# Attention bias read straight from its row table, with the query order reversed inside each 128-token block in projection, attention and output mixing

A Trainium2 kernel in raw Bass, reviewed for correctness before it was run.

## The reference

~~~python
import math
import jax, jax.numpy as jnp
from jax import lax
import numpy as np
D_MODEL = 1024
BATCH = 1
SEQ = 2048
DEPTH = 1
N_MIXERS = 3
D_FF = 4 * D_MODEL
RMS_EPS = 1e-6
NEG_INF = -1e30
NUM_BUCKETS = 32
REL_MAX_DISTANCE = 2048
DA_HEAD_DIM = 64
DA_HEADS = D_MODEL // (2 * DA_HEAD_DIM)
DA_Q_BLOCK = 128
LRU_WIDTH = D_MODEL
LRU_BLOCK_WIDTH = 256
LRU_BLOCKS = LRU_WIDTH // LRU_BLOCK_WIDTH
CONV_WIDTH = 4
LRU_C = 8.0
DIL_HEAD_DIM = 64
DIL_HEADS = D_MODEL // DIL_HEAD_DIM
DIL_PATTERNS = ((128, 1), (512, 4), (2048, 16))
DIL_GROUPS = len(DIL_PATTERNS)
BAND_BLOCK = 128
N_BIAS_COLS = 2 * DA_HEADS
kernel_name = 'hybrid_diffattn_rglru_dilated_adaln'
def rms_norm(x, gain):
    xf = x.astype(jnp.float32)
    y = xf * lax.rsqrt(jnp.mean(xf * xf, axis=-1, keepdims=True) + RMS_EPS)
    return (y * gain.astype(jnp.float32)).astype(x.dtype)
def modulate(h, shift, scale):
    return h * (1.0 + scale[:, None, :]) + shift[:, None, :]
def t5_bucket(dist):
    n = jnp.maximum(dist, 0)
    max_exact = NUM_BUCKETS // 2
    nf = jnp.maximum(n, max_exact).astype(jnp.float32)
    large = max_exact + (jnp.log(nf / max_exact) / math.log(REL_MAX_DISTANCE / max_exact)
                         * (NUM_BUCKETS - max_exact)).astype(jnp.int32)
    large = jnp.minimum(large, NUM_BUCKETS - 1)
    return jnp.where(n < max_exact, n, large)
def differential_attention(h, w_qkv, w_o, q_gain, k_gain, lam_q1, lam_k1, lam_q2, lam_k2,
                           sub_gain, rel_bias, lambda_init):
    B, S, _ = h.shape
    q, k, v = jnp.split(h @ w_qkv, 3, axis=-1)
    q = rms_norm(q.reshape(B, S, DA_HEADS, 2, DA_HEAD_DIM), q_gain) * (DA_HEAD_DIM ** -0.5)
    k = rms_norm(k.reshape(B, S, DA_HEADS, 2, DA_HEAD_DIM), k_gain)
    v = v.reshape(B, S, DA_HEADS, 2 * DA_HEAD_DIM)
    lam = (jnp.exp(jnp.sum(lam_q1.astype(jnp.float32) * lam_k1.astype(jnp.float32)))
           - jnp.exp(jnp.sum(lam_q2.astype(jnp.float32) * lam_k2.astype(jnp.float32)))
           + lambda_init)
    bq = min(DA_Q_BLOCK, S)
    outs = []
    for j in range(S // bq):
        q0, kv_len = j * bq, (j + 1) * bq
        s = jnp.einsum('bqhmd,bkhmd->bhmqk', q[:, q0:kv_len], k[:, :kv_len]).astype(jnp.float32)
        dist = jnp.arange(q0, kv_len)[:, None] - jnp.arange(kv_len)[None, :]
        bias = rel_bias[t5_bucket(dist)].reshape(bq, kv_len, DA_HEADS, 2).transpose(2, 3, 0, 1)
        s = jnp.where(dist >= 0, s + bias.astype(jnp.float32), NEG_INF)
        p = jax.nn.softmax(s, axis=-1)
        p = p[:, :, 0] - lam * p[:, :, 1]
        outs.append(jnp.einsum('bhqk,bkhe->bqhe', p.astype(v.dtype), v[:, :kv_len]))
    o = jnp.concatenate(outs, axis=1)
    o = rms_norm(o, sub_gain) * (1.0 - lambda_init)
    return o.reshape(B, S, D_MODEL) @ w_o
def rglru_block(h, w_in, conv_w, conv_b, w_x, b_x, w_a, b_a, a_param, w_out):
    B, S, _ = h.shape
    y, u = jnp.split(h @ w_in, 2, axis=-1)
    u_pad = jnp.pad(u, ((0, 0), (CONV_WIDTH - 1, 0), (0, 0)))
    conv = conv_b
    for tap in range(CONV_WIDTH):
        start = CONV_WIDTH - 1 - tap
        conv = conv + u_pad[:, start:start + S] * conv_w[tap]
    u = conv
    ub = u.reshape(B, S, LRU_BLOCKS, LRU_BLOCK_WIDTH)
    gate_x = jax.nn.sigmoid((jnp.einsum('bsni,nij->bsnj', ub, w_x).reshape(B, S, LRU_WIDTH) + b_x).astype(jnp.float32))
    gate_a = jax.nn.sigmoid((jnp.einsum('bsni,nij->bsnj', ub, w_a).reshape(B, S, LRU_WIDTH) + b_a).astype(jnp.float32))
    log_a = -LRU_C * gate_a * jax.nn.softplus(-a_param.astype(jnp.float32))
    a = jnp.exp(log_a)
    b = jnp.sqrt(-jnp.expm1(2.0 * log_a)) * (gate_x * u.astype(jnp.float32))
    def combine(left, right):
        a_l, b_l = left
        a_r, b_r = right
        return a_l * a_r, a_r * b_l + b_r
    _, hs = lax.associative_scan(combine, (a, b), axis=1)
    out = hs.astype(h.dtype) * jax.nn.gelu(y, approximate=True)
    return out @ w_out
def dilated_branch(q, k, v, dilation, sub_window, rel_bias):
    B, S, H, d = q.shape
    L = S // dilation
    bq = min(BAND_BLOCK, L)
    nb = -(-L // bq)
    pad = nb * bq - L
    def to_blocks(t):
        t = t.reshape(B, L, dilation, H, d)
        t = jnp.pad(t, ((0, 0), (0, pad), (0, 0), (0, 0), (0, 0)))
        t = t.reshape(B, nb, bq, dilation, H, d).transpose(1, 0, 3, 4, 2, 5)
        return t.reshape(nb, B * dilation, H, bq, d)
    def with_prev(t):
        prev = jnp.concatenate([jnp.zeros_like(t[:1]), t[:-1]], axis=0)
        return jnp.concatenate([prev, t], axis=3)
    qb = to_blocks(q)
    kb = with_prev(to_blocks(k))
    vb = with_prev(to_blocks(v))
    rel = jnp.arange(bq)[:, None] + bq - jnp.arange(2 * bq)[None, :]
    band = (rel >= 0) & (rel <= sub_window)
    bias = rel_bias[t5_bucket(rel * dilation)].transpose(2, 0, 1).astype(jnp.float32)
    in_current = jnp.arange(2 * bq) >= bq
    def block_step(args):
        j, qj, kj, vj = args
        s = jnp.einsum('nhqd,nhkd->nhqk', qj, kj).astype(jnp.float32) + bias
        mask = band & ((j > 0) | in_current)[None, :]
        s = jnp.where(mask, s, NEG_INF)
        m = jnp.max(s, axis=-1, keepdims=True)
        p = jnp.exp(s - m)
        den = jnp.sum(p, axis=-1)
        o = jnp.einsum('nhqk,nhkd->nhqd', (p / den[..., None]).astype(vj.dtype), vj).astype(jnp.float32)
        return o, m[..., 0] + jnp.log(den)
    o, lse = lax.map(block_step, (jnp.arange(nb), qb, kb, vb))
    o = o.reshape(nb, B, dilation, H, bq, d).transpose(1, 0, 4, 2, 3, 5)
    o = o.reshape(B, nb * bq, dilation, H, d)[:, :L].reshape(B, S, H, d)
    lse = lse.reshape(nb, B, dilation, H, bq).transpose(1, 0, 4, 2, 3)
    lse = lse.reshape(B, nb * bq, dilation, H)[:, :L].reshape(B, S, H)
    return o, lse
def dilated_attention(h, w_qkv, w_o, q_gain, k_gain, rel_bias):
    B, S, _ = h.shape
    o_acc, lse_acc = None, None
    for g, (window, dilation) in enumerate(DIL_PATTERNS):
        cols = w_qkv[:, g * 3 * D_MODEL:(g + 1) * 3 * D_MODEL]
        q, k, v = jnp.split(h @ cols, 3, axis=-1)
        q = rms_norm(q.reshape(B, S, DIL_HEADS, DIL_HEAD_DIM), q_gain) * (DIL_HEAD_DIM ** -0.5)
        k = rms_norm(k.reshape(B, S, DIL_HEADS, DIL_HEAD_DIM), k_gain)
        v = v.reshape(B, S, DIL_HEADS, DIL_HEAD_DIM)
        o_g, lse_g = dilated_branch(q, k, v, dilation, window // dilation, rel_bias)
        if o_acc is None:
            o_acc, lse_acc = o_g, lse_g
        else:
            lse_new = jnp.logaddexp(lse_acc, lse_g)
            o_acc = (o_acc * jnp.exp(lse_acc - lse_new)[..., None]
                     + o_g * jnp.exp(lse_g - lse_new)[..., None])
            lse_acc = lse_new
    return o_acc.astype(h.dtype).reshape(B, S, D_MODEL) @ w_o
def squared_relu_mlp(h, w1, w2):
    return jnp.square(jax.nn.relu(h @ w1)) @ w2
def setup_inputs(seed: int = 0) -> dict:
    key = jax.random.key(seed)
    ks = iter(jax.random.split(key, 40))
    n_a = len(range(0, DEPTH, N_MIXERS))
    n_b = len(range(1, DEPTH, N_MIXERS))
    n_c = len(range(2, DEPTH, N_MIXERS))
    D, W = D_MODEL, LRU_WIDTH
    def nrm(shape, scale):
        return jax.random.normal(next(ks), shape, jnp.float32) * scale
    def gain(shape):
        return 1.0 + nrm(shape, 0.05)
    inp = {}
    inp['x'] = nrm((BATCH, SEQ, D), 1.0)
    inp['c'] = nrm((BATCH, D), 1.0)
    inp['rel_bias'] = nrm((NUM_BUCKETS, N_BIAS_COLS), 0.5)
    inp['w_ada'] = nrm((DEPTH, D, 6 * D), 0.5 * D ** -0.5)
    inp['b_ada'] = nrm((DEPTH, 6 * D), 0.02)
    inp['norm_mix'] = gain((DEPTH, D))
    inp['norm_mlp'] = gain((DEPTH, D))
    inp['mlp_w1'] = nrm((DEPTH, D, D_FF), D ** -0.5)
    inp['mlp_w2'] = nrm((DEPTH, D_FF, D), D_FF ** -0.5)
    inp['da_w_qkv'] = nrm((n_a, D, 3 * D), D ** -0.5)
    inp['da_w_o'] = nrm((n_a, D, D), D ** -0.5)
    inp['da_q_gain'] = gain((n_a, DA_HEAD_DIM))
    inp['da_k_gain'] = gain((n_a, DA_HEAD_DIM))
    inp['da_lam_q1'] = nrm((n_a, DA_HEAD_DIM), 0.1)
    inp['da_lam_k1'] = nrm((n_a, DA_HEAD_DIM), 0.1)
    inp['da_lam_q2'] = nrm((n_a, DA_HEAD_DIM), 0.1)
    inp['da_lam_k2'] = nrm((n_a, DA_HEAD_DIM), 0.1)
    inp['da_sub_gain'] = gain((n_a, 2 * DA_HEAD_DIM))
    inp['lru_w_in'] = nrm((n_b, D, 2 * W), D ** -0.5)
    inp['lru_conv_w'] = nrm((n_b, CONV_WIDTH, W), CONV_WIDTH ** -0.5)
    inp['lru_conv_b'] = nrm((n_b, W), 0.02)
    inp['lru_w_x'] = nrm((n_b, LRU_BLOCKS, LRU_BLOCK_WIDTH, LRU_BLOCK_WIDTH), LRU_BLOCK_WIDTH ** -0.5)
    inp['lru_b_x'] = nrm((n_b, W), 0.02)
    inp['lru_w_a'] = nrm((n_b, LRU_BLOCKS, LRU_BLOCK_WIDTH, LRU_BLOCK_WIDTH), LRU_BLOCK_WIDTH ** -0.5)
    inp['lru_b_a'] = nrm((n_b, W), 0.02)
    a_c = jax.random.uniform(next(ks), (n_b, W), jnp.float32, minval=0.9, maxval=0.999)
    a0 = a_c ** (1.0 / LRU_C)
    inp['lru_a_param'] = jnp.log(a0) - jnp.log1p(-a0)
    inp['lru_w_out'] = nrm((n_b, W, D), W ** -0.5)
    inp['dil_w_qkv'] = nrm((n_c, D, DIL_GROUPS * 3 * D), D ** -0.5)
    inp['dil_w_o'] = nrm((n_c, D, D), D ** -0.5)
    inp['dil_q_gain'] = gain((n_c, DIL_HEAD_DIM))
    inp['dil_k_gain'] = gain((n_c, DIL_HEAD_DIM))
    return inp
def reference(x, c, rel_bias, w_ada, b_ada, norm_mix, norm_mlp, mlp_w1, mlp_w2,
              da_w_qkv, da_w_o, da_q_gain, da_k_gain, da_lam_q1, da_lam_k1, da_lam_q2, da_lam_k2, da_sub_gain,
              lru_w_in, lru_conv_w, lru_conv_b, lru_w_x, lru_b_x, lru_w_a, lru_b_a, lru_a_param, lru_w_out,
              dil_w_qkv, dil_w_o, dil_q_gain, dil_k_gain):
    mod = jnp.einsum('bd,ldk->lbk', jax.nn.silu(c), w_ada) + b_ada[:, None, :]
    for i in range(DEPTH):
        shift1, scale1, gate1, shift2, scale2, gate2 = jnp.split(mod[i], 6, axis=-1)
        h = modulate(rms_norm(x, norm_mix[i]), shift1, scale1)
        kind, slot = i % N_MIXERS, i // N_MIXERS
        if kind == 0:
            lambda_init = 0.8 - 0.6 * math.exp(-0.3 * i)
            y = differential_attention(h, da_w_qkv[slot], da_w_o[slot], da_q_gain[slot], da_k_gain[slot],
                                       da_lam_q1[slot], da_lam_k1[slot], da_lam_q2[slot], da_lam_k2[slot],
                                       da_sub_gain[slot], rel_bias, lambda_init)
        elif kind == 1:
            y = rglru_block(h, lru_w_in[slot], lru_conv_w[slot], lru_conv_b[slot], lru_w_x[slot], lru_b_x[slot],
                            lru_w_a[slot], lru_b_a[slot], lru_a_param[slot], lru_w_out[slot])
        else:
            y = dilated_attention(h, dil_w_qkv[slot], dil_w_o[slot], dil_q_gain[slot], dil_k_gain[slot], rel_bias)
        x = x + gate1[:, None, :] * y
        h = modulate(rms_norm(x, norm_mlp[i]), shift2, scale2)
        x = x + gate2[:, None, :] * squared_relu_mlp(h, mlp_w1[i], mlp_w2[i])
    return x
_drawn_inputs = setup_inputs
def setup_inputs(seed=0):
    import zlib
    import numpy as np
    out = dict(_drawn_inputs(seed))
    spreads = {}
    factors = {'norm_mix': 8.0,
     'da_q_gain': 8.0,
     'da_k_gain': 8.0,
     'da_lam_q1': 8.0,
     'da_lam_k1': 28.46,
     'da_lam_q2': 8.0,
     'da_lam_k2': 8.0,
     'da_sub_gain': 4.732,
     'norm_mlp': 3.26}
    for name, (base, spread) in spreads.items():
        noise = np.random.default_rng([zlib.crc32(name.encode()), seed]).standard_normal(out[name].shape)
        drawn = base * np.exp(spread * noise) if base else spread * noise
        out[name] = __import__('jax').numpy.asarray(drawn.astype(out[name].dtype))
    for name, factor in factors.items():
        out[name] = (out[name] * factor).astype(out[name].dtype)
    return out
~~~

## The kernel before

This version passed the check below.

Parts that the change does not touch are left out, as marked.

~~~python
import math
from contextlib import ExitStack
import concourse.bass as bass
import numpy as np
from concourse import mybir
F32 = mybir.dt.float32
F32R = mybir.dt.float32r
ALU = mybir.AluOpType
ACT = mybir.ActivationFunctionType
AX_X = mybir.AxisListType.X
P = 128
D = 1024
S = 2048
F = 4 * D
DB = D // P
TB = S // P
HD = 64
HEADS = D // (2 * HD)
BANK = 512
SUPER = S // BANK
EPS = 1e-6
LAMBDA_INIT = 0.8 - 0.6 * math.exp(-0.3 * 0)
BUCKETS = 32
REL_MAX = 2048
MASK = 1e30
DIAG = S + P
FAR = 3.0e38
def bucket_table():
    dist = S - 1 - np.arange(DIAG)
    n = np.maximum(dist, 0)
    exact = BUCKETS // 2
    nf = np.maximum(n, exact).astype(np.float32)
    steps = np.log(nf / np.float32(exact)) / np.float32(math.log(REL_MAX / exact)) * np.float32(BUCKETS - exact)
    large = np.minimum(exact + steps.astype(np.int32), BUCKETS - 1)
    bucket = np.where(n < exact, n, large)
    bucket = np.where(dist < 0, BUCKETS, bucket)
    return (np.arange(BUCKETS + 1)[:, None] == bucket[None, :]).astype(np.float32)
class Scratch:
    def __init__(self, nc):
        def dram(name, shape):
            return nc.dram_tensor(name, shape, F32, kind="Internal").ap()
        self.bias_row = dram("bias_row", (2 * HEADS, DIAG))
        self.bias_skew = dram("bias_skew", (2 * HEADS, P * (DIAG + 1)))
        self.qk_hi = dram("qk_hi", (2 * HEADS, P, S))
        self.qk_lo = dram("qk_lo", (2 * HEADS, P, S))
        self.v_hi = dram("v_hi", (HEADS, P, TB, P))
        self.v_lo = dram("v_lo", (HEADS, P, TB, P))
        self.o_t = dram("o_t", (HEADS, P, S))
        self.l_sum = dram("l_sum", (P, TB, HEADS))
        self.x1 = dram("x1", (S, D))
        self.h2_hi = dram("h2_hi", (P, DB, S))
        self.h2_lo = dram("h2_lo", (P, DB, S))
def f32(ap):
    return ap.bitcast(F32)
def settle(eng, passed):
    eng.sem_inc(passed, 1)
class Persist:
    def __init__(self, nc, ctx):
        def sb(name, shape, dt=F32):
            return ctx.enter_context(nc.sbuf_tensor(name, shape, dt))
        self.ident = sb("ident", [P, P])
        self.mod = sb("mod", [P, 6 * DB])
        self.affine = sb("affine", [P, 2, DB])
        self.neg_lambda = sb("neg_lambda", [P, 1])
        self.qk_gain = sb("qk_gain", [P, 4])
        self.sub_gain = sb("sub_gain", [P, 1])
        self.eps = sb("eps", [P, 1])
        self.passed = ctx.enter_context(nc.semaphore("passed"))
def modulate(nc, ins, keep, scr, ht_hi, ht_lo):
    ADA_N = 512
    CHUNKS = 6 * D // ADA_N
    CJ = ADA_N // P
    with ExitStack() as ctx:
        def sb(name, shape, dt=F32):
            return ctx.enter_context(nc.sbuf_tensor(name, shape, dt))
        def pb(name, shape):
            return ctx.enter_context(nc.psum_tensor(name, shape, F32))
        def sem(name):
            return ctx.enter_context(nc.semaphore(name))
        ada = sb("ada", [P, 2, DB, ADA_N])
# ... lines 81 to 93 left out
        ps_row = pb("ps_row", [2 * HEADS, BANK])
        ps_t = [pb(f"ps_t{i}", [P, BANK]) for i in range(4)]
        small_in = sem("small_in")
        ada_in = [sem(f"ada_in{i}") for i in range(2)]
        x_in = sem("x_in")
        ident_ok = sem("ident_ok")
        pool_ok = sem("pool_ok")
        silu_a = sem("silu_a")
        silu_d = sem("silu_d")
        mod_part = sem("mod_part")
        mod_ok_d = sem("mod_ok_d")
        mod_ok = sem("mod_ok")
        lam_d = sem("lam_d")
        lam_a = sem("lam_a")
        rel_ok = sem("rel_ok")
        row_mm = sem("row_mm")
        row_ok = sem("row_ok")
        row_out = sem("row_out")
        skew_out = sem("skew_out")
        x_sq = sem("x_sq")
        x_sd = sem("x_sd")
        x_ri = sem("x_ri")
        x_n = sem("x_n")
        x_t = sem("x_t")
        h_f = sem("h_f")
        h_hi = sem("h_hi")
        h_lo = sem("h_lo")
        SMALL = 17
        ada_v = ins["w_ada"][0].rearrange("(b p) n -> p b n", p=P)
        x_v = ins["x"][0].rearrange("(t p) d -> p t d", p=P)
        with nc.Block() as block:
            @block.sync
            def _(sp):
                with nc.allow_non_contiguous_dma(reason="columns of small vectors"):
                    col = lambda a: a.rearrange("(b p) -> p b", p=P)
                    loads = [(ccol[:, 0, :], col(ins["c"][0])), (bcol[:], col(ins["b_ada"][0])),
                             (ncol[:, 0, :], col(ins["norm_mix"][0])), (ncol[:, 1, :], col(ins["norm_mlp"][0])),
                             (keep.sub_gain[:], col(ins["da_sub_gain"][0]))]
                    for half in range(2):
                        at = slice(half * HD, half * HD + HD)
                        for g, name in ((0, "da_q_gain"), (1, "da_q_gain"), (2, "da_k_gain"), (3, "da_k_gain")):
                            loads.append((keep.qk_gain[at, g:g + 1], ins[name][0].rearrange("(p b) -> p b", b=1)))
                    for n, name in enumerate(("da_lam_q1", "da_lam_k1", "da_lam_q2", "da_lam_k2")):
                        loads.append((lam[:, n, :], ins[name].to_broadcast([P, HD])))
                    assert len(loads) == SMALL
                    for to, src in loads:
                        sp.dma_start(to, src).then_inc(small_in, 16)
                sp.dma_start(rel[0:BUCKETS, :], ins["rel_bias"]).then_inc(small_in, 16)
                sp.dma_start(hot[:], ins["buckets"]).then_inc(small_in, 16)
                for n in range(CHUNKS):
                    if n >= 2:
                        sp.wait_ge(mod_part, n - 1)
                    sp.dma_start(ada[:, n % 2], ada_v[:, :, n * ADA_N:(n + 1) * ADA_N]).then_inc(ada_in[n % 2], 16)
                sp.wait_ge(row_ok, -(-DIAG // BANK))
                sp.dma_start(scr.bias_row, row[:]).then_inc(row_out, 16)
                sp.wait_ge(row_out, 16)
                for m in range(2 * HEADS):
                    sp.dma_start(scr.bias_skew[m].rearrange("(p y) -> p y", p=P)[:, 0:DIAG],
                                 scr.bias_row[m:m + 1, :].to_broadcast([P, DIAG])).then_inc(skew_out, 16)
                sp.wait_ge(skew_out, 16 * 2 * HEADS)
            @block.gpsimd
            def _(pool):
                nc.gpsimd.memset(keep.ident[:], 0.0).then_inc(pool_ok, 1)
                pool.wait_ge(pool_ok, 1)
                nc.gpsimd.affine_select(out=keep.ident[:], in_=keep.ident[:], compare_op=ALU.not_equal, fill=1.0,
                                        base=0, pattern=[[-1, P]], channel_multiplier=1).then_inc(ident_ok, 1)
            @block.scalar
            def _(act):
                for t in range(4):
                    act.dma_start(xg[:, t], x_v[:, t]).then_inc(x_in, 16)
                act.wait_ge(small_in, 16 * (SMALL + 2))
                nc.scalar.activation(ccol[:, 1, :], ccol[:, 0, :], ACT.Exp, scale=-1.0).then_inc(silu_a, 1)
                act.wait_ge(lam_d, 2)
                nc.scalar.activation(lam_s[:, 2:4], lam_s[:, 0:2], ACT.Exp).then_inc(lam_a, 1)
                act.wait_ge(silu_d, 1)
                for g in range(SUPER):
                    if g:
                        for t in range(4):
                            act.wait_ge(x_t, 8 * g)
                            act.dma_start(xg[:, t], x_v[:, 4 * g + t]).then_inc(x_in, 16)
                    for t in range(4 * g, 4 * g + 4):
                        act.wait_ge(x_in, 64 * (g + 1))
                        if t:
                            act.wait_ge(x_sq, t)
                        nc.scalar.activation(sq[:], xg[:, t % 4], ACT.Square,
                                             accum_out=stat[:, 0, t:t + 1]).then_inc(x_sq, 1)
                    act.wait_ge(x_sq, 4 * g + 4)
                    nc.scalar.activation(stat[:, 1, 4 * g:4 * g + 4], stat[:, 0, 4 * g:4 * g + 4], ACT.Sqrt,
                                         bias=keep.eps[:], scale=1.0 / D).then_inc(x_sd, 1)
                    for d in range(DB):
                        n = DB * g + d
# ... lines 185 to 245 left out
            def _(pe):
                def ada_chunk(n):
                    pe.wait_ge(ada_in[n % 2], 16 * (n // 2 + 1))
                    for j in range(CJ):
                        for b in range(DB):
                            mm = nc.tensor.matmul(ps_mod[:, n * CJ + j:n * CJ + j + 1], ada[:, n % 2, b, j * P:(j + 1) * P],
                                                  ccol[:, 0, b:b + 1], start=(b == 0), stop=(b == DB - 1))
                    mm.then_inc(mod_part, 1)
                def transposes(g):
                    pe.wait_ge(x_n, 4 * g + 4)
                    for d in range(DB):
# ... lines 257 to 259 left out
                        for t in range(4):
                            mm = nc.tensor.transpose(ps_t[n % 4][:, t * P:(t + 1) * P], xg[:, t, d * P:(d + 1) * P],
                                                     keep.ident[:])
                        mm.then_inc(x_t, 1)
                pe.wait_ge(rel_ok, 1)
                pe.wait_ge(silu_d, 1)
# ... lines 266 to 279 left out
def project(nc, ins, keep, scr, ht_hi, ht_lo):
    with ExitStack() as ctx:
        def sb(name, shape, dt=F32):
            return ctx.enter_context(nc.sbuf_tensor(name, shape, dt))
        def pb(name, shape):
            return ctx.enter_context(nc.psum_tensor(name, shape, F32))
        def sem(name):
            return ctx.enter_context(nc.semaphore(name))
# ... lines 288 to 314 left out
        QK, V = 4, 2
# ... lines 316 to 320 left out
        with nc.Block() as block:
            def split_hi(act, c, first=False):
                for b in range(DB):
                    act.wait_ge(w_in[b], c * 16 + 16)
# ... lines 325 to 336 left out
            def _(sp):
                def load(c):
                    for b in range(DB):
                        sp.dma_start(w_raw[:, b], w_v[:, b, bass.ds(c * BANK, BANK)]).then_inc(w_in[b], 16)
                def load_next(c):
                    sp.wait_ge(w_hi_ok, c * DB + DB)
# ... lines 343 to 352 left out
                with sp.Fori(0, QK) as c:
                    load_next(c)
                    for t in range(TB):
                        sp.wait_ge(hi_ok, c * TB + t + 1)
                        settle(sp, keep.passed)
                        sp.dma_start(qkh[:, bass.ds(c * 4, 4), t * P:(t + 1) * P], heads(p_hi[:, t % 2])).then_inc(
                            stored[t % 2], 16)
                        sp.wait_ge(lo_ok, c * TB + t + 3)
                        settle(sp, keep.passed)
                        sp.dma_start(qkl[:, bass.ds(c * 4, 4), t * P:(t + 1) * P], heads(p_lo[:, t % 2])).then_inc(
                            stored[t % 2], 16)
                for v in range(V):
                    if v < V - 1:
                        load_next(QK + v)
                    for t in range(TB):
                        sp.wait_ge(v_hi_ok, v * TB + t + 1)
                        sp.dma_start(vh[:, 4 * v:4 * v + 4, t], heads(p_hi[:, t % 2])).then_inc(stored[t % 2], 16)
                        sp.wait_ge(ps_free, (QK + v) * TB + t + 5)
                        sp.dma_start(vl[:, 4 * v:4 * v + 4, t], heads(p_lo[:, t % 2])).then_inc(stored[t % 2], 16)
                for parity in range(2):
                    sp.wait_ge(stored[parity], 32 * (1 + (QK + V) * TB // 2))
            @block.gpsimd
            def _(pool):
                with pool.Fori(0, QK) as c:
                    for t in range(TB):
                        n = c * TB + t
                        pool.wait_ge(qt_ok, n + 3)
                        pool.wait_ge(stored[t % 2], (c * (TB // 2) + t // 2 + 1) * 32)
                        settle(pool, keep.passed)
                        nc.gpsimd.tensor_copy(p_hi[:, t % 2], qt[:, t % 2]).then_inc(hi_ok, 1)
                        pool.wait_ge(hi_ok, n + 1)
                        nc.gpsimd.tensor_tensor(p_lo[:, t % 2], qt[:, t % 2], f32(p_hi[:, t % 2]),
                                                ALU.subtract).then_inc(lo_ok, 1)
            @block.scalar
            def _(act):
                split_hi(act, 0, first=True)
                with act.Fori(0, QK) as c:
                    for t in range(TB):
# ... lines 391 to 401 left out
                        nc.scalar.activation(qt[:, t % 2], pst[t % 2][:], ACT.Copy,
                                             scale=keep.qk_gain[:, bass.ds(c, 1)]).then_inc(qt_ok, 1)
                for v in range(V):
                    for t in range(TB):
                        if v < V - 1 and t == TB - 1:
                            split_hi(act, QK + v + 1)
                        act.wait_ge(mm_ok, (QK + v) * TB + t + 1)
                        act.wait_ge(stored[t % 2], 32 * (QK * TB // 2 + (v * TB + t) // 2 + 1))
                        nc.scalar.copy(p_hi[:, t % 2], ps[t % 4][:]).then_inc(v_hi_ok, 1)
            @block.vector
# ... lines 412 to 433 left out
                        dve.wait_ge(v_hi_ok, v * TB + t + 1)
                        nc.vector.tensor_tensor(p_lo[:, t % 2], ps[t % 4][:], f32(p_hi[:, t % 2]),
                                                ALU.subtract).then_inc(ps_free, 1)
            @block.tensor
            def _(pe):
                def product(c, t):
                    n = c * TB + t
                    pe.wait_ge(ps_free, n + 1)
                    tok = slice(t * P, (t + 1) * P)
                    for b in range(DB):
                        if t == 0:
                            pe.wait_ge(w_lo_ok, c * DB + b + 1)
                        nc.tensor.matmul(ps[t % 4][:], ht_hi[:, b, tok], w_hi[:, b], start=(b == 0), stop=False)
                        nc.tensor.matmul(ps[t % 4][:], ht_hi[:, b, tok], w_lo[:, b], start=False, stop=False)
                        mm = nc.tensor.matmul(ps[t % 4][:], ht_lo[:, b, tok], w_hi[:, b], start=False, stop=(b == DB - 1))
                        if t == TB - 1 and b < DB - 1:
                            mm.then_inc(w_free, 1)
                    mm.then_inc(mm_ok, 1)
                def transposes(c, t):
                    n = c * TB + t
                    pe.wait_ge(ps_free, n + 5)
                    pe.wait_ge(qt_ok, n + 1)
                    for k in range(4):
                        mm = nc.tensor.transpose(pst[t % 2][:, k * P:(k + 1) * P], qn[:, t % 2, k * P:(k + 1) * P],
                                                 keep.ident[:])
                    mm.then_inc(t_ok, 1)
                product(0, 0)
                with pe.Fori(0, QK) as c:
                    for t in range(1, TB):
                        product(c, t)
                        transposes(c, t - 1)
                    product(c + 1, 0)
                    transposes(c, TB - 1)
                for v in range(V):
                    for t in range(1 if v == 0 else 0, TB):
                        product(QK + v, t)
def attend(nc, keep, scr):
    UNIT = 2 * BANK
    STEPS = TB
    SLOTS = 5
    WAYS = 2
    def keys(i):
        return (STEPS - i) * P
    def units(i):
        return -(-keys(i) // UNIT)
    def groups(i):
        return -(-keys(i) // BANK)
    def units_before(i):
        return sum(2 * units(k) for k in range(i))
    def groups_before(i):
        return sum(groups(k) for k in range(i))
    def pv_before(q):
        return sum(SUPER - k for k in range(q))
    UNITS, GROUPS, PV_GROUPS = units_before(STEPS), groups_before(STEPS), pv_before(SUPER)
    EACH = GROUPS // WAYS
    assert GROUPS % (2 * WAYS) == 0 and PV_GROUPS % SLOTS == 0 and UNITS % 2 == 0
    PV_AT = {4: [(0, 0), (0, 1)], 5: [(0, 2)], 6: [(0, 3)], 8: [(1, 0)], 9: [(1, 1)], 10: [(1, 2)],
             12: [(2, 0)], 13: [(2, 1)]}
    OUT_AT = {7: 0, 11: 1, 14: 2}
# ... lines 493 to 498 left out
    with ExitStack() as ctx:
        def sb(name, shape, dt=F32):
            return ctx.enter_context(nc.sbuf_tensor(name, shape, dt))
        def pb(name, shape):
            return ctx.enter_context(nc.psum_tensor(name, shape, F32))
        def sem(name):
            return ctx.enter_context(nc.semaphore(name))
# ... lines 506 to 550 left out
        with nc.Block() as block:
            @block.sync
            def _(sp):
                halves = (slice(0, HD), slice(HD, P))
                def load_chunk(h, c):
                    cols = slice(c * BANK, (c + 1) * BANK)
                    def part(src, i):
                        return src[bass.ds(i, 1)].rearrange("i (m d) s -> d (i m) s", m=2)[:, :, cols]
                    moves = []
                    for half in halves:
                        moves.append((k_hi[half, :, cols], part(scr.qk_hi, h + HEADS)))
                        moves.append((k_lo[half, :, cols], part(scr.qk_lo, h + HEADS)))
                    moves += [(q_st[halves[0], :, cols], part(scr.qk_hi, h)), (q_st[halves[1], :, cols], part(scr.qk_lo, h))]
                    for to, src in moves:
                        sp.dma_start(f32(to), src).then_inc(qk_in[c], 16)
                def load_v(h, c):
                    at = slice(4 * c, 4 * c + 4)
                    for to, src in ((v_hi, scr.v_hi), (v_lo, scr.v_lo)):
                        sp.dma_start(f32(to[:, at]), src[bass.ds(h, 1)].rearrange("i p t e -> p (i t) e")[:, at]).then_inc(
                            v_in[c], 16)
                def load_bias(h, x):
                    src = scr.bias_skew[bass.ds(h * 2, 2)][:, 0:P * DIAG].rearrange("m (p y) -> p m y", p=P)
                    sp.dma_start(bias[:, :, x * BANK:(x + 1) * BANK],
                                 src[:, :, P - 1 + x * BANK:P - 1 + (x + 1) * BANK]).then_inc(b_in[x], 16)
                def store_o(h, q):
                    cols = slice((SUPER - 1 - q) * BANK, (SUPER - q) * BANK)
                    sp.wait_ge(o_ok, h * SUPER + q + 2)
                    settle(sp, keep.passed)
                    sp.dma_start(scr.o_t[bass.ds(h, 1)].rearrange("i p s -> p (i s)")[:, cols], o_sb[:, q % 2]).then_inc(
                        o_out[q % 2], 16)
                def head(h, last):
                    for q in range(SUPER):
                        c = SUPER - 1 - q
                        if not last:
                            sp.wait_ge(s_ok, h * UNITS + units_before(4 * q + 4))
                            settle(sp, keep.passed)
                            load_chunk(h + 1, c)
                            sp.wait_ge(a_ok, h * UNITS + units_before(4 * q + 4) + 2)
                            settle(sp, keep.passed)
                            load_bias(h + 1, q)
                            if q:
                                sp.wait_ge(pv_ok, h * PV_GROUPS + pv_before(q) + SLOTS)
# ... lines 593 to 622 left out
            def _(pe):
                def scores(h, i, m, u):
# ... lines 625 to 629 left out
                    for b in range(2 * u, min(2 * u + 2, groups(i))):
# ... lines 631 to 634 left out
                        for k in (k_hi, k_lo):
                            mm = nc.tensor.matmul(out, q_st[:, m, q_cols], k[:, m, b * BANK:b * BANK + w],
                                                  start=(k is k_hi), stop=(k is k_lo))
                    mm.then_inc(s_ok, 1)
                def transposes(h, i, g):
                    n = groups_before(i) + g
# ... lines 641 to 644 left out
                    for k in range(w // P):
                        at = g * BANK + k * P
                        mm = nc.tensor.transpose(ps_t[bank_of(n)][:, k * P:(k + 1) * P], sc[:, i % 2, 0, at:at + P],
                                                 keep.ident[:])
                    mm.then_inc(t_ok, 1)
                def pv(h, q, g):
                    s = SUPER - 1 - q
# ... lines 652 to 658 left out
                    for kb in range(4 * g, 4 * g + 4):
                        c0 = max(kb - 4 * s, 0) * P
                        for v, p in ((v_hi, p_lo), (v_lo, p_hi), (v_hi, p_hi)):
                            mm = nc.tensor.matmul(ps_o[:, c0:BANK], v[:, kb], p[:, slot, kb % 4, c0:BANK],
                                                  start=(kb == 0 and p is p_lo),
                                                  stop=(kb == 4 * s + 3 and v is v_hi and p is p_hi))
                    mm.then_inc(pv_ok, 1)
                def head(h, last):
                    for i in range(STEPS):
# ... lines 668 to 724 left out
            @block.gpsimd
            def _(pool):
                def head(h, last):
                    for i in range(STEPS):
                        for g in range(groups(i)):
# ... lines 730 to 732 left out
                            w = min(BANK, keys(i) - g * BANK)
                            pool.wait_ge(odd_hi, h * EACH + n // 2 + 2)
                            nc.gpsimd.tensor_tensor(slot_view(p_lo, i, g, w),
                                                    tf[:, (n // 2) % 2, 0:w].rearrange("p (k c) -> p k c", c=P),
# ... lines 737 to 739 left out
            def _(dve):
                def add_bias(h, i, m, u, first=False):
                    n = units_before(i) + m * units(i) + u
                    dve.wait_ge(s_ok, h * UNITS + n + 1)
                    w = min(UNIT, keys(i) - u * UNIT)
                    x0 = i * P + u * UNIT
                    if i == 0 and m == 0:
                        for x in (2 * u, 2 * u + 1):
                            dve.wait_ge(b_in[x], (h + 1) * 16)
                    if u:
                        dve.wait_ge(a_ok, h * UNITS + n + 2)
# ... lines 751 to 804 left out
def mix(nc, ins, keep, scr):
    with ExitStack() as ctx:
        def sb(name, shape, dt=F32):
            return ctx.enter_context(nc.sbuf_tensor(name, shape, dt))
        def pb(name, shape):
            return ctx.enter_context(nc.psum_tensor(name, shape, F32))
        def sem(name):
            return ctx.enter_context(nc.semaphore(name))
# ... lines 813 to 896 left out
        with nc.Block() as block:
            @block.sync
            def _(sp):
                def load_o(b):
                    if b.reaches(2):
                        sp.wait_ge(ta_ok, b.t - 1)
                        settle(sp, keep.passed)
                    sp.dma_start(ot[:, b.side], ot_v[:, :, bass.ds(b.t * P, P)]).then_inc(o_in[b.side], 16)
                def load_x(b):
                    if b.reaches(2):
                        sp.wait_ge(x1_ok, b.t - 1)
                        settle(sp, keep.passed)
                    sp.dma_start(xr[:, b.side], ins["x"][0][bass.ds(b.t * P, P)]).then_inc(x_in[b.side], 16)
                def store_x1(b):
                    sp.wait_ge(x1_ok, b.t + 1)
                    settle(sp, keep.passed)
                    sp.dma_start(scr.x1[bass.ds(b.t * P, P)], x1[:, b.side]).then_inc(x1_out[b.side], 16)
                def store_h(b):
                    for part_ok, part, to in ((hhi_ok, h_hi, scr.h2_hi), (hlo_ok, h_lo, scr.h2_lo)):
                        sp.wait_ge(part_ok, b.t + 1)
                        settle(sp, keep.passed)
                        sp.dma_start(to[:, :, bass.ds(b.t * P, P)], f32(blocks(part[:, b.side]))).then_inc(h_out[b.side], 16)
                def body(at):
                    if at(3).valid() and at(3).reaches(2):
# ... lines 921 to 930 left out
                for hh in range(HEADS):
                    if hh >= 2:
                        sp.wait_ge(wo_lo_ok, hh - 1)
                    sp.dma_start(wo_raw[:, hh % 2], wo_v[hh]).then_inc(wo_in[hh % 2], 16)
                for k in range(2):
                    load_x(Block(0, k))
# ... lines 937 to 940 left out
            @block.gpsimd
            def _(pool):
                def second_lo(b):
                    pool.wait_ge(hhi_ok, b.t + 1)
                    nc.gpsimd.tensor_tensor(h_lo[:, b.side], hf[:, b.side], f32(h_hi[:, b.side]), ALU.subtract
                                            ).then_inc(hlo_ok, 1)
# ... lines 947 to 951 left out
            def _(act):
# ... lines 953 to 960 left out
                def first_hi(b):
                    act.wait_ge(tb_ok, b.t + 1)
                    if b.reaches(2):
                        act.wait_ge(y_ok, 2 * b.t - 2)
                    nc.scalar.copy(o_hi[:, b.side], ps_b[:]).then_inc(ohi_ok, 1)
                def second_norm(b):
                    act.wait_ge(x1_ok, b.t + 1)
# ... lines 968 to 995 left out
                for hh in range(HEADS):
                    act.wait_ge(wo_in[hh % 2], 16 * (hh // 2 + 1))
                    nc.scalar.activation(wo_hi[:, hh], wo_raw[:, hh % 2], ACT.Copy, scale=keep.sub_gain[:]).then_inc(wo_hi_ok, 1)
                iterations(act, body)
            @block.vector
            def _(dve):
                def gate_row(first, j):
                    if j:
                        dve.wait_ge(gate_m, j)
                    nc.vector.tensor_scalar(diag[:], keep.ident[:], keep.mod[:, first + j:first + j + 1], None,
                                            ALU.mult).then_inc(gate_d, 1)
                def head_rows(b):
# ... lines 1008 to 1019 left out
                    if b.reaches(1):
                        dve.wait_ge(tb_ok, b.t)
                    nc.vector.tensor_tensor(blocks(on[:]), blocks(ps_a[:]), wide(st[:, 1]), ALU.mult).then_inc(on_ok, 1)
                def first_lo(b):
                    dve.wait_ge(ohi_ok, b.t + 1)
                    nc.vector.tensor_tensor(o_lo[:, b.side], ps_b[:], f32(o_hi[:, b.side]), ALU.subtract).then_inc(olo_ok, 1)
                def gated(b, n):
                    at = slice(n * BANK, (n + 1) * BANK)
# ... lines 1028 to 1063 left out
                for hh in range(HEADS):
                    dve.wait_ge(wo_hi_ok, hh + 1)
                    nc.vector.scalar_tensor_tensor(out=wo_lo[:, hh], in0=wo_raw[:, hh % 2], scalar=keep.sub_gain[:],
                                                   in1=f32(wo_hi[:, hh]), op0=ALU.mult, op1=ALU.subtract
                                                   ).then_inc(wo_lo_ok, 1)
                iterations(dve, body)
            @block.tensor
            def _(pe):
                def transposes_a(b):
                    pe.wait_ge(o_in[b.side], 16 * b.turn + 16)
                    if b.reaches(1):
                        pe.wait_ge(on_ok, b.t)
                    for hh in range(HEADS):
                        mm = nc.tensor.transpose(ps_a[:, hh * P:(hh + 1) * P], ot[:, b.side, hh], keep.ident[:])
                    mm.then_inc(ta_ok, 1)
                def transposes_b(b):
                    pe.wait_ge(on_ok, b.t + 1)
                    if b.reaches(1):
                        pe.wait_ge(olo_ok, b.t)
                    for hh in range(HEADS):
                        mm = nc.tensor.transpose(ps_b[:, hh * P:(hh + 1) * P], on[:, hh * P:(hh + 1) * P], keep.ident[:])
                    mm.then_inc(tb_ok, 1)
                def product(b, n):
                    pe.wait_ge(olo_ok, b.t + 1)
                    if b.reaches(1):
                        pe.wait_ge(gy_ok, 2 * b.t - 1 + n)
                    else:
                        pe.wait_ge(gate_ok, 1)
                        pe.wait_ge(wo_lo_ok, HEADS)
                    at = slice(n * BANK, (n + 1) * BANK)
                    for hh in range(HEADS):
                        hs = slice(hh * P, (hh + 1) * P)
                        nc.tensor.matmul(ps_y[:, at], o_hi[:, b.side, hs], wo_hi[:, hh, at], start=(hh == 0), stop=False)
                        nc.tensor.matmul(ps_y[:, at], o_hi[:, b.side, hs], wo_lo[:, hh, at], start=False, stop=False)
                        mm = nc.tensor.matmul(ps_y[:, at], o_lo[:, b.side, hs], wo_hi[:, hh, at], start=False,
                                              stop=(hh == HEADS - 1))
                    mm.then_inc(y_ok, 1)
                def transposes_d(b):
                    pe.wait_ge(xn_ok, b.t + 1)
                    if b.reaches(1):
                        pe.wait_ge(hf_ok, b.t)
                    for d in range(DB):
                        mm = nc.tensor.transpose(ps_d[:, d * P:(d + 1) * P], xn[:, d * P:(d + 1) * P], keep.ident[:])
                    mm.then_inc(td_ok, 1)
                def body(at):
                    if at(0).valid():
# ... lines 1110 to 1118 left out
                for j in range(DB):
                    pe.wait_ge(gate_d, j + 1)
                    nc.tensor.matmul(ps_y[:, j * P:(j + 1) * P], ones[:], diag[:], start=True, stop=True).then_inc(gate_m, 1)
                iterations(pe, body)
def mlp(nc, ins, keep, scr, out):
    HALVES = 2
    HT = S // HALVES
    FC = 256
    CHUNKS = F // FC
    FB = FC // P
    TG = HT // BANK
    HB = HT // P
    UB = BANK // P
    NB = D // BANK
    with ExitStack() as ctx:
        def sb(name, shape, dt=F32):
            return ctx.enter_context(nc.sbuf_tensor(name, shape, dt))
        def pb(name, shape):
            return ctx.enter_context(nc.psum_tensor(name, shape, F32))
        def sem(name):
            return ctx.enter_context(nc.semaphore(name))
# ... lines 1140 to 1172 left out
        YB = UB * NB
# ... lines 1174 to 1189 left out
        with nc.Block() as block:
            @block.sync
            def _(sp):
                def load_w(i, f):
                    sp.wait_ge(w_lo_ok[0], i + 1)
                    settle(sp, keep.passed)
                    sp.dma_start(raw[0], w1_v[:, :, bass.ds(f * FC, FC)]).then_inc(w_in[0], 16)
                    sp.wait_ge(w_lo_ok[1], i + 1)
                    settle(sp, keep.passed)
                    sp.dma_start(raw[1], w2_v[:, bass.ds(f * FB, FB)]).then_inc(w_in[1], 16)
                def load_h(half, g):
                    if half:
                        sp.wait_ge(mh_ok, (half * CHUNKS - 1) * TG * FB + (g + 1) * FB)
                    at = half * HT + g * BANK
                    for to, src in ((h_hi, scr.h2_hi), (h_lo, scr.h2_lo)):
                        sp.dma_start(f32(to[:, :, g * BANK:(g + 1) * BANK]), src[:, :, at:at + BANK]).then_inc(h_in[g], 16)
                sp.sem_inc(w_lo_ok[0], 1)
                sp.sem_inc(w_lo_ok[1], 1)
# ... lines 1208 to 1227 left out
            @block.gpsimd
            def _(pool):
                def w2_gate(i):
                    pool.wait_ge(w_in[1], i * 16 + 16)
                    for b in range(FB):
                        g = nc.gpsimd.tensor_tensor(raw[1][:, b], raw[1][:, b], gate[:], ALU.mult)
                    g.then_inc(w2g_ok, 1)
                def unit_lo(i, g):
                    for fb in range(FB):
                        b = (i * TG + g) * FB + fb
                        pool.wait_ge(ghi_ok, b + 1)
                        nc.gpsimd.tensor_tensor(g_lo[:, g, fb], r[:, fb], f32(g_hi[:, g, fb]), ALU.subtract).then_inc(glo_ok, 1)
                def head(half, i):
                    w2_gate(i)
                    unit_lo(i, 0)
                def body(half, i, parity, last):
# ... lines 1244 to 1246 left out
                    if not last:
                        unit_lo(i + 1, 0)
                pool.wait_ge(gate_ok, NB)
                rounds(pool, head, body)
            @block.scalar
# ... lines 1252 to 1323 left out
            def _(pe):
                def hidden(half, i, g, parity):
# ... lines 1326 to 1329 left out
                    for fb in range(FB):
# ... lines 1331 to 1334 left out
                        for d in range(DB):
                            nc.tensor.matmul(ps, w1_hi[:, parity, d, fs], h_hi[:, d, at], start=(d == 0), stop=False)
                            nc.tensor.matmul(ps, w1_hi[:, parity, d, fs], h_lo[:, d, at], start=False, stop=False)
                            mm = nc.tensor.matmul(ps, w1_lo[:, parity, d, fs], h_hi[:, d, at], start=False, stop=(d == DB - 1))
                        mm.then_inc(mh_ok, 1)
                def products(i, g, parity):
                    if g == 0:
                        pe.wait_ge(w_lo_ok[1], i + 2)
                    pe.wait_ge(glo_ok, (i * TG + g) * FB + FB + 2)
                    for k in range(YB):
# ... lines 1345 to 1348 left out
                        for fb in range(FB):
                            nc.tensor.matmul(ps_y[k % 4][:], g_hi[:, g, fb, ts], w2_hi[:, parity, fb, at], start=(fb == 0), stop=False)
                            nc.tensor.matmul(ps_y[k % 4][:], g_hi[:, g, fb, ts], w2_lo[:, parity, fb, at], start=False, stop=False)
                            mm = nc.tensor.matmul(ps_y[k % 4][:], g_lo[:, g, fb, ts], w2_hi[:, parity, fb, at], start=False,
                                                  stop=(fb == FB - 1))
                        mm.then_inc(y_ok, 1)
                def head(half, i):
                    hidden(half, i, 0, 0)
# ... lines 1357 to 1368 left out
def decoder_layer(nc, ins, out):
    scr = Scratch(nc)
    with ExitStack() as ctx:
        keep = Persist(nc, ctx)
        with ExitStack() as both:
            ht_hi = both.enter_context(nc.sbuf_tensor("ht_hi", [P, DB, S], F32R))
            ht_lo = both.enter_context(nc.sbuf_tensor("ht_lo", [P, DB, S], F32R))
# ... lines 1376 to 1380 left out
_INS = ["x", "c", "rel_bias", "w_ada", "b_ada", "norm_mix", "norm_mlp", "mlp_w1", "mlp_w2", "da_w_qkv", "da_w_o",
        "da_q_gain", "da_k_gain", "da_lam_q1", "da_lam_k1", "da_lam_q2", "da_lam_k2", "da_sub_gain"]
def kernel(**inputs):
# ... lines 1384 to 1387 left out
    for name in _INS:
        a = np.ascontiguousarray(inputs[name])
        arrays[f"in_{name}"] = a
        ins[name] = nc.dram_tensor(f"in_{name}", a.shape, mybir.dt.from_np(a.dtype), kind="ExternalInput").ap()
    table = bucket_table()
    arrays["in_buckets"] = table
    ins["buckets"] = nc.dram_tensor("in_buckets", table.shape, F32, kind="ExternalInput").ap()
    out = nc.dram_tensor("out", (1, S, D), F32, kind="ExternalOutput").ap()
# ... lines 1396 to 1399 left out
~~~

## The change

The change drops the skewed DRAM copy of the relative-position bias and the sixteen DMAs that built it. Each head now loads its bias tile from `bias_row` through an overlapping access pattern, in which partition p starts p elements further along the row. That pattern puts the queries of each 128-token block in reverse order on the partitions. The query transposes in `project` therefore multiply by an exchange matrix `keep.mirror`, and `transposes_b` in `mix` multiplies by it again to restore token order before the output projection.

~~~diff
--- before.py
+++ after.py
@@ -39,9 +39,8 @@
     def __init__(self, nc):
         def dram(name, shape):
             return nc.dram_tensor(name, shape, F32, kind="Internal").ap()
         self.bias_row = dram("bias_row", (2 * HEADS, DIAG))
-        self.bias_skew = dram("bias_skew", (2 * HEADS, P * (DIAG + 1)))
         self.qk_hi = dram("qk_hi", (2 * HEADS, P, S))
         self.qk_lo = dram("qk_lo", (2 * HEADS, P, S))
         self.v_hi = dram("v_hi", (HEADS, P, TB, P))
         self.v_lo = dram("v_lo", (HEADS, P, TB, P))
@@ -58,8 +57,9 @@
     def __init__(self, nc, ctx):
         def sb(name, shape, dt=F32):
             return ctx.enter_context(nc.sbuf_tensor(name, shape, dt))
         self.ident = sb("ident", [P, P])
+        self.mirror = sb("mirror", [P, P])
         self.mod = sb("mod", [P, 6 * DB])
         self.affine = sb("affine", [P, 2, DB])
         self.neg_lambda = sb("neg_lambda", [P, 1])
         self.qk_gain = sb("qk_gain", [P, 4])
@@ -108,9 +108,8 @@
         rel_ok = sem("rel_ok")
         row_mm = sem("row_mm")
         row_ok = sem("row_ok")
         row_out = sem("row_out")
-        skew_out = sem("skew_out")
         x_sq = sem("x_sq")
         x_sd = sem("x_sd")
         x_ri = sem("x_ri")
         x_n = sem("x_n")
@@ -146,18 +145,18 @@
                     sp.dma_start(ada[:, n % 2], ada_v[:, :, n * ADA_N:(n + 1) * ADA_N]).then_inc(ada_in[n % 2], 16)
                 sp.wait_ge(row_ok, -(-DIAG // BANK))
                 sp.dma_start(scr.bias_row, row[:]).then_inc(row_out, 16)
                 sp.wait_ge(row_out, 16)
-                for m in range(2 * HEADS):
-                    sp.dma_start(scr.bias_skew[m].rearrange("(p y) -> p y", p=P)[:, 0:DIAG],
-                                 scr.bias_row[m:m + 1, :].to_broadcast([P, DIAG])).then_inc(skew_out, 16)
-                sp.wait_ge(skew_out, 16 * 2 * HEADS)
             @block.gpsimd
             def _(pool):
                 nc.gpsimd.memset(keep.ident[:], 0.0).then_inc(pool_ok, 1)
                 pool.wait_ge(pool_ok, 1)
                 nc.gpsimd.affine_select(out=keep.ident[:], in_=keep.ident[:], compare_op=ALU.not_equal, fill=1.0,
                                         base=0, pattern=[[-1, P]], channel_multiplier=1).then_inc(ident_ok, 1)
+                nc.gpsimd.memset(keep.mirror[:], 0.0).then_inc(pool_ok, 1)
+                pool.wait_ge(pool_ok, 2)
+                nc.gpsimd.affine_select(out=keep.mirror[:], in_=keep.mirror[:], compare_op=ALU.not_equal, fill=1.0,
+                                        base=1 - P, pattern=[[1, P]], channel_multiplier=1)
             @block.scalar
             def _(act):
                 for t in range(4):
                     act.dma_start(xg[:, t], x_v[:, t]).then_inc(x_in, 16)
@@ -448,23 +447,24 @@
                         mm = nc.tensor.matmul(ps[t % 4][:], ht_lo[:, b, tok], w_hi[:, b], start=False, stop=(b == DB - 1))
                         if t == TB - 1 and b < DB - 1:
                             mm.then_inc(w_free, 1)
                     mm.then_inc(mm_ok, 1)
-                def transposes(c, t):
+                def transposes(c, t, order):
                     n = c * TB + t
                     pe.wait_ge(ps_free, n + 5)
                     pe.wait_ge(qt_ok, n + 1)
                     for k in range(4):
                         mm = nc.tensor.transpose(pst[t % 2][:, k * P:(k + 1) * P], qn[:, t % 2, k * P:(k + 1) * P],
-                                                 keep.ident[:])
+                                                 order[:])
                     mm.then_inc(t_ok, 1)
                 product(0, 0)
-                with pe.Fori(0, QK) as c:
-                    for t in range(1, TB):
-                        product(c, t)
-                        transposes(c, t - 1)
-                    product(c + 1, 0)
-                    transposes(c, TB - 1)
+                for first, order in ((0, keep.mirror), (QK // 2, keep.ident)):
+                    with pe.Fori(first, first + QK // 2) as c:
+                        for t in range(1, TB):
+                            product(c, t)
+                            transposes(c, t - 1, order)
+                        product(c + 1, 0)
+                        transposes(c, TB - 1, order)
                 for v in range(V):
                     for t in range(1 if v == 0 else 0, TB):
                         product(QK + v, t)
 def attend(nc, keep, scr):
@@ -568,11 +568,10 @@
                     for to, src in ((v_hi, scr.v_hi), (v_lo, scr.v_lo)):
                         sp.dma_start(f32(to[:, at]), src[bass.ds(h, 1)].rearrange("i p t e -> p (i t) e")[:, at]).then_inc(
                             v_in[c], 16)
                 def load_bias(h, x):
-                    src = scr.bias_skew[bass.ds(h * 2, 2)][:, 0:P * DIAG].rearrange("m (p y) -> p m y", p=P)
-                    sp.dma_start(bias[:, :, x * BANK:(x + 1) * BANK],
-                                 src[:, :, P - 1 + x * BANK:P - 1 + (x + 1) * BANK]).then_inc(b_in[x], 16)
+                    rows = bass.AP(scr.bias_row.tensor, x * BANK, [[1, P], [DIAG, 2 * HEADS], [1, BANK]])
+                    sp.dma_start(bias[:, :, x * BANK:(x + 1) * BANK], rows[:, bass.ds(h * 2, 2)]).then_inc(b_in[x], 16)
                 def store_o(h, q):
                     cols = slice((SUPER - 1 - q) * BANK, (SUPER - q) * BANK)
                     sp.wait_ge(o_ok, h * SUPER + q + 2)
                     settle(sp, keep.passed)
@@ -1080,9 +1079,9 @@
                     pe.wait_ge(on_ok, b.t + 1)
                     if b.reaches(1):
                         pe.wait_ge(olo_ok, b.t)
                     for hh in range(HEADS):
-                        mm = nc.tensor.transpose(ps_b[:, hh * P:(hh + 1) * P], on[:, hh * P:(hh + 1) * P], keep.ident[:])
+                        mm = nc.tensor.transpose(ps_b[:, hh * P:(hh + 1) * P], on[:, hh * P:(hh + 1) * P], keep.mirror[:])
                     mm.then_inc(tb_ok, 1)
                 def product(b, n):
                     pe.wait_ge(olo_ok, b.t + 1)
                     if b.reaches(1):
~~~

## The check

The check is the build for the chip, then a run in the instruction-level simulator with its race detector on. The run must end, and the outputs must be finite and agree with the reference within bounds. The ways it can end:

A. it passes
B. a data race: two accesses to the same memory (SBUF, PSUM or DRAM) that nothing orders, a PSUM bank conflict among them
C. a semaphore race: a wait that different increments can meet, or an increment or clear that is not ordered with a wait and can change what the wait sees
D. deadlock or hang: instructions wait on each other for ever, whether the build finds the cycle, the simulator stops, or the run times out
E. NaN or inf turns up in an output or on the way
F. wrong values: finite, but they differ from the reference by more than the check allows
G. a read of memory that was never written or still holds another tile's data, or an access out of bounds
H. the build refuses the kernel: no space, an operand or instruction that the hardware rules do not allow, or a check of the builder such as low-precision accumulation
I. the chip stops the program with an error

## The review, before the run

**Bias index.** The old path read `bias_row[x + P-1-p]`, because a row pitch of DIAG+1 was read back with pitch DIAG from offset P-1. The new pattern `[[1, P], [DIAG, 2 * HEADS], [1, BANK]]` gives `bias_row[x + p]`. With row j meaning dist = S-1-j, partition p holds the distance of query P-1-p. For query block STEPS-1-i and key k, x is i·P + k, and S-1-x-p' equals S-P-x+p when p' = P-1-p. The causal mask is part of the row (dist < 0 takes bucket 32), so it follows the same order.

**Bounds.** The largest column is 3·512 + 511 + 127 = 2174, below DIAG = 2176. Slicing dim 1 with `bass.ds(h * 2, 2)` leaves [P, 2, BANK], the destination's shape. The last dimension is contiguous. The source overlaps, but only the destination of a DMA must name each element once.

**Mirror matrix.** `base=1 - P, pattern=[[1, P]], channel_multiplier=1` with `not_equal` fills 1 where p + j = 127. The transpose computes in.T @ mirror, so output column j takes input row 127-j. Products with 0 and 1 are exact for finite data.

**Which blocks are mirrored.** c = 0, 1 are query columns and c = 2, 3 are key columns. The loops are `Fori(0, 2)` with mirror and `Fori(2, 4)` with ident. At c = 1 the tail runs `product(2, 0)` and then `transposes(1, 15, mirror)`; the second loop resumes at `product(2, 1)`. The tail at c = 3 runs `product(4, 0)`, and the V loop starts at t = 1. All 64 transposes and 96 products keep their order and their semaphore values.

**Downstream order.** Score rows, row statistics and `l_sum` sit on mirrored partitions. The transposes of `sc` keep ident, so `o_t` has mirrored columns inside each 128 block. The `c0` cut in `pv` is a multiple of P and is unaffected. `transposes_a` keeps ident, so `ps_a` rows match the `l_sum` partitions. `transposes_b` with mirror undoes the reversal before `o_hi` meets `wo_hi` and the natural-order residual. Two reversals lie on the path from token to token, and none falls on K or V.

**Ordering of `bias_row`.** SP writes it, waits `row_out` ≥ 16, and is the engine that later issues `load_bias`. No later writer is shown. The destination is still guarded by the `a_ok` wait, and `b_in` still gets 16 per load.

**Ordering of `keep.mirror`.** The memset raises `pool_ok` to 2, Pool waits for 2, and then the select runs. The earlier wait for 1 cannot be met by the second memset, which is issued after it. The final `affine_select` has no increment. Its readers are PE in the later blocks of `project` and `mix`, so the block-end drain and barrier must order it. Data left by `modulate` for later blocks, such as `ht_lo`, appears to rely on the same barrier.

**Space.** `mirror` adds 512 bytes per partition for the whole kernel. In `modulate` the visible large tiles are `ht_hi` and `ht_lo` (128 KiB), `ada` (32), `xg` (16), `sq` (4), and `hot` and `row` (8.5 each), about 197 KiB. The usable size is about 208 KiB by the Trainium skill's SBUF page. `attend` comes to roughly 200 KiB by inferred shapes, and `mlp` is similar. This probably fits, but hidden tiles could use up the margin.

**Least trusted place.** It is the use of `nc.tensor.transpose` with a permutation that is not the identity. The skill's TensorE page describes the operation as in.T @ identity, which supports it. If the simulator ignored the operand, the queries would stay in natural order under a reversed bias, and the values would be wrong. The SBUF margin comes next.

**Numerics.** Splits, sums and norms see the same numbers in permuted rows, so accuracy is unchanged.

A 84%, B 3%, C 1%, D 1%, E 1%, F 4%, G 1%, H 5%, I 0%.

Forecast: A

## The result

The version passed the check.

## Why

**The bias index and the query order changed together.** The old skew had pitch DIAG+1 when written and DIAG when read, with offset P-1. Partition p therefore held `bias_row` column x + P-1-p.

The new `rows` pattern, `[[1, P], [DIAG, 2 * HEADS], [1, BANK]]`, gives column x + p. Column j stands for dist = S-1-j, and x = i·P + k. Partition p thus holds the distance from key k to token P-1-p of query block STEPS-1-i. The mask is part of the row, so it reverses too. The last column read is 2174, and the row has 2176.

**The mirror is exact, and in `project` it sits only on queries.** `base=1 - P, pattern=[[1, P]], channel_multiplier=1` fills where p + j = 127. Output column j of the transpose then takes input row 127-j. A base of -P would have left column 0 of the matrix all zero (not run).

The two loops cover c = 0, 1 with `keep.mirror` and c = 2, 3 with `keep.ident`, which are the query and key columns. With the mirror on all four, the keys would be reversed against V and against the bias (not run).

**The semaphore counts are unchanged.** The split loop still calls `product(c + 1, 0)` before `transposes(c, TB - 1, order)` in each trip. PE issues product(0, 0), then 16 products in each of four trips, then 15 and 16 for V, 96 in all. There are 64 transpose groups. Each call derives its waits from the same c and t as before, so no other engine sees a different count.

**The reversal is undone once, at the right point.** Between the two mirrors, the score rows, `l_sum` and the columns of `o_t` all carry the reversed order. No step shown mixes one query with another. The rows of `ps_a` follow the columns of `o_t`, so they meet statistics on their own partitions; `keep.ident` in `transposes_a` leaves the 128 columns of each head in place. `transposes_b` uses `keep.mirror`, so `o_hi` and `o_lo` reach `product` in token order, as the residual `x` needs.

Moving the mirror to `transposes_a` would not have restored token order: the partitions of `ot` are the 128 columns of a head, so the mirror would have reversed those columns against `wo_hi` and left the tokens reversed. Leaving it out would have added each result to the wrong token (neither was run).

**Ordering.** `sp.wait_ge(row_out, 16)` stays, so the row is in DRAM, and its SBUF source has been read, before SP goes on. SP also issues `load_bias`. The bias tile is still overwritten only after the `a_ok` wait, and each load still adds 16 to `b_in[x]`.

For `keep.mirror`, `pool.wait_ge(pool_ok, 2)` orders the memset before the select. The select itself increments nothing. Its readers are on PE in later blocks, so the end of the `modulate` block has to order them. The race detector raised nothing, which agrees with that.

**What the evidence settles.** If the transpose had ignored its third operand, queries in token order would have met a reversed bias and mask. A pass on values makes that very unlikely in the simulator. The build passed as well, so the extra 512 bytes per partition fit.

It does not settle how much space remains, how the block end is implemented, or whether the change saves time. No run with one part left out is shown.

## On a chip

The Trainium skill's page on TensorE describes the transpose mode only with an identity operand, so nothing shown measures whether a chip's transpose applies a reversed identity as the simulator did. That a DMA source may name elements more than once is allowed by the skill's rules; the block-end ordering of `keep.mirror` on a chip rests on nothing shown.

## The review in hindsight

The review forecast a pass and was right. The deciding step was the count of reversals: "Two reversals lie on the path from token to token, and none falls on K or V." It rested on worked indices for the bias pattern, the mirror matrix and the c ranges of both loops, and on the check that `l_sum` and `ps_a` agree in partition order.

It named the transpose with a non-identity matrix as the least trusted place and said what an ignored operand would do. That made the value check informative on exactly this point.

One weakness is real though harmless: "`attend` comes to roughly 200 KiB by inferred shapes, and `mlp` is similar" shows no sum behind it, unlike the figure for `modulate`. The space question was closed by the build, not by the review.

## What to carry to other kernels

When a change permutes the rows of one operand, list every tensor indexed by that row up to the point where the order is restored: bias, mask, per-row statistics, stored outputs and residual. Each must carry the permutation or be reached after it is undone, and any step in between that mixes rows needs its own check. When a loop is split in two to change one operand, recount the calls at the seam and check that each wait value still comes from the same global index.
